# A change to a kernel

A Trainium2 kernel in Tile. Each change is traced through the code before it is run; then its result is given, and at the end why.

## The inputs

From the reference program:

~~~python
D_MODEL = 1024
BATCH = 1
SEQ = 512
DEPTH = 2
GRID_W = 64
CTX_LEN = 256
N_MIXERS = 2
EPS = 1e-6
NA_HEADS = 16
NA_HEAD_DIM = D_MODEL // NA_HEADS
WIN_H = 8
WIN_W = 16
HG_HEADS = 8
HG_EXPAND = 128
HG_FDIM = HG_HEADS * HG_EXPAND
HG_HEAD_V = D_MODEL // HG_HEADS
CHUNK = 64
D_FF = -(-(8 * D_MODEL) // (3 * 256)) * 256
N_NA_LAYERS = (DEPTH + 1) // 2
N_HG_LAYERS = DEPTH // 2
ATT_PATTERNS = ((128, 1), (512, 4), (2048, 16))
N_ATT_GROUPS = 3
ATT_HEADS_PER_GROUP = 4
ATT_HEAD_DIM = 128
ATT_QKV = N_ATT_GROUPS * ATT_HEADS_PER_GROUP * ATT_HEAD_DIM
ATT_OUT = ATT_HEADS_PER_GROUP * ATT_HEAD_DIM
ATT_BLOCK = 128
RET_HEADS = 4
RET_QK_DIM = D_MODEL // RET_HEADS
RET_V_DIM = D_MODEL // RET_HEADS
RET_QK = RET_HEADS * RET_QK_DIM
RET_WIDTH = RET_HEADS * RET_V_DIM
RET_CHUNK = 128
ROPE_BASE = 10000.0
NEG_INF = -1e30
SPLIT_SIZES = (ATT_QKV, ATT_QKV, ATT_QKV, ATT_OUT, RET_QK, RET_QK, RET_WIDTH, RET_WIDTH, D_MODEL, D_MODEL)
IN_WIDTH = sum(SPLIT_SIZES)
def setup_inputs(seed=0):
    out = dict(first_inputs(seed))
    for name, value in second_inputs(seed + 1).items():
        if name != "x":
            out[name + "_2"] = value
    return out
def setup_inputs(seed=0):
    import zlib
    import numpy as np
    out = dict(_drawn_inputs(seed))
    spreads = {}
    factors = {'norm1_g': 5.918,
     'norm2_g': 2.892,
     'na_q_gain': 8.0,
     'na_k_gain': 8.0,
     'na_rpb': 6.495,
     'hg_lower': 4.837,
     'hg_norm_g': 7.287,
     'norm_w_2': 8.0,
     'b_ada_2': 8.0,
     'ret_gn_w_2': 27.793,
     'final_norm_w_2': 33.733}
    for name, (base, spread) in spreads.items():
        noise = np.random.default_rng([zlib.crc32(name.encode()), seed]).standard_normal(out[name].shape)
        drawn = base * np.exp(spread * noise) if base else spread * noise
        out[name] = jnp.asarray(drawn.astype(out[name].dtype))
    for name, factor in factors.items():
        out[name] = (out[name] * factor).astype(out[name].dtype)
    return out
~~~

## The kernel

This version passes the check below. Parts that the changes do not touch are left out, as marked.

~~~python
import math
from contextlib import ExitStack, nullcontext
import numpy as np
import concourse.bass as bass
import concourse.tile as tile
from concourse import mybir
F32 = mybir.dt.float32
F32R = mybir.dt.float32r
BF = mybir.dt.bfloat16
I32 = mybir.dt.int32
U8 = mybir.dt.uint8
AF = mybir.ActivationFunctionType
OP = mybir.AluOpType
AX = mybir.AxisListType
D = 1024
KT = 8
EPS = 1e-6
NEG = -1e30
LAT, CTX = 512, 256
FF = 2816
GW, ROWS = 64, 8
KBASE = (0, 8, 24, 32)
BOFF = (16, 8, 8, 0)
BVAR = (0, 1, 1, 2)
# ... lines 25 to 34 left out
for _ in range(4):
# ... lines 36 to 40 left out
class Acts:
# ... lines 42 to 45 left out
    def row(self, k):
        return [x[:, k, :] for x in self.lat]
    def crow(self, k):
        return [x[k // 4][:, k % 4, :] for x in self.ctx]
    def tok(self, k, t):
        if t < 4:
            return [x[:, k, t * 128:(t + 1) * 128] for x in self.lat]
        return [x[k // 4][:, k % 4, (t - 4) * 128:(t - 3) * 128] for x in self.ctx]
class Prog:
    def __init__(self, ctx, tc, I, out, upto=None, dump=None):
        self.ctx, self.tc, self.nc, self.I, self.out = ctx, tc, tc.nc, I, out
        self.upto, self.dump = upto, dump or {}
        P = lambda name, **k: ctx.enter_context(tc.tile_pool(name=name, **k))
        self.sb = P("sb", bufs=1)
        self.dr = P("dr", bufs=1, space=bass.MemoryType.DRAM)
# ... lines 61 to 63 left out
        self.rows = {}
        self.pending = []
        self.nstat = 0
        self.nacc = 3
    held = ()
    def psum(self):
        return self.tc.tile_pool(name="ps", bufs=1, reuse_waits="tile", space=bass.MemoryType.PSUM)
    def x4(self, name="x"):
        return self.sb.tile([128, 1024], F32, name=name, tag="x4", bufs=6)
    def t2(self, name="t", n=512, dt=F32):
        return self.sb.tile([128, n], dt, name=name, tag="t2", bufs=6)
    def tt(self, tag, bufs, n=512, dt=F32):
        return self.tp.tile([128, n], dt, name=tag, tag=tag, bufs=bufs)
    def acc(self, n=512):
        return self.ps.tile([128, n], F32, name="pacc", tag="acc", bufs=self.nacc)
    def weights(self, srcs, kt, own=None):
        nc = self.nc
        n = sum(s.shape[2] for s in srcs)
        parts = []
        step, big = 512 // n, 1024 // n
        for k in range(0, kt, step):
            if k % big == 0:
                raw = self.sb.tile([128, big, n], F32, name="wraw", tag="wraw", bufs=3)
# ... lines 87 to 96 left out
                hi = self.sb.tile([128, step, n], F32R, name="whi", tag="whi", bufs=6)
# ... lines 98 to 105 left out
    def wcols(self, w, c0, n, k0=0, kt=KT):
        return w[k0 * 128:(k0 + kt) * 128, c0:c0 + n].rearrange("(k p) n -> p k n", p=128)
    def mm3(self, out, lh, rh, first, last):
        nc = self.nc
        nc.tensor.matmul(out, lh[0], rh[0], start=first, stop=False)
        nc.tensor.matmul(out, lh[0], rh[1], start=False, stop=False)
        self.lastmm = nc.tensor.matmul(out, lh[1], rh[0], start=False, stop=last)
    def rsqrt(self, ss, scale, n, name="rs"):
        V = self.nc.vector
        t, r, u = (self.sb.tile([128, n], F32, name=name + x, tag="rs" + x, bufs=4) for x in "mru")
        V.tensor_scalar(t, ss, scale, EPS, op0=OP.mult, op1=OP.add)
        V.tensor_scalar(u.bitcast(I32), t.bitcast(I32), 1, None, op0=OP.logical_shift_right)
        V.tensor_scalar(r.bitcast(I32), u.bitcast(I32), -1.0, float(0x5f3759df), op0=OP.mult, op1=OP.add)
        for _ in range(3):
# ... lines 120 to 141 left out
    def setup(self):
        nc, sb, I = self.nc, self.sb, self.I
        self.cols = sb.tile([128, NCOL], F32, name="cols")
        nc.sync.dma_start(self.cols, I["cols"])
        self.idf = sb.tile([128, 128], F32, name="idf")
# ... lines 147 to 152 left out
        nc.vector.tensor_scalar(self.ones, self.idf, 0.0, 1.0, op0=OP.mult, op1=OP.add)
# ... lines 154 to 164 left out
    def ada_first(self):
        nc, sb, ps = self.nc, self.sb, self.ps
        cc = self.cc = sb.tile([128, 8, 2], F32, name="cc")
        nc.vector.tensor_copy(cc[:, :, 0], self.cact[:, 0, :])
        nc.vector.tensor_copy(cc[:, :, 1], self.cact[:, 1, :])
        sel = sb.tile([128, 2, 2], F32, name="sel")
        nc.gpsimd.memset(sel, 0.0)
        for v in range(2):
            nc.gpsimd.memset(sel[:, v, v:v + 1], 1.0)
        w = self.I["ada_w"][0]
        rows = self.tp.tile([2, 8, 256], F32, name="adarows")
        later = []
        for c in range(8):
            halves = []
            for h in range(2):
                raw = self.tp.tile([128, 4, 256], F32, name="araw", tag="araw", bufs=12)
                nc.sync.dma_start(raw, self.wcols(w, c * 256, 256, 4 * h, 4))
                halves.append(raw)
            raw = lambda k: halves[k // 4][:, k % 4, :]
            out = lambda c, pm: nc.scalar.activation(rows[:, c, :], pm, AF.Copy)
            if c in (1, 3, 5):
                accs = []
                for v in range(2):
                    acc = self.tp.tile([128, 256], F32, name="gacc", tag="gacc", bufs=4)
                    nc.vector.tensor_scalar(acc, raw(0), cc[:, 0, v:v + 1], None, op0=OP.mult)
                    for k in range(1, KT):
                        nc.vector.scalar_tensor_tensor(acc, raw(k), cc[:, k, v:v + 1], acc, op0=OP.mult, op1=OP.add)
                    accs.append(acc)
                later.append((c, accs))
                continue
            pm = ps.tile([2, 256], F32, name="pm", tag="s", bufs=2)
            for k in range(KT):
                nc.tensor.matmul(pm, cc[:, k, :], raw(k), start=(k == 0), stop=(k == KT - 1))
            out(c, pm)
            if c in (4, 6, 7):
                c, accs = later.pop(0)
                pm = ps.tile([2, 256], F32, name="pm", tag="s", bufs=2)
                for v in range(2):
                    nc.tensor.matmul(pm, sel[:, v, :], accs[v], start=(v == 0), stop=(v == 1))
                out(c, pm)
        pc = ps.tile([128, 16, 2], F32, name="pc", tag="s", bufs=2)
        for j in range(16):
            nc.tensor.transpose(pc[:, j, :], rows[:, j // 2, (j % 2) * 128:(j % 2 + 1) * 128], self.idf[0:2, 0:2])
        b = self.col("ada_b0")
        m = sb.tile([128, 2, 16], F32, name="m1")
        A = sb.tile([128, 2, 8], F32, name="A1")
        for v in range(2):
            nc.vector.tensor_add(m[:, v, :], pc[:, :, v], b[:, 0:16])
            nc.vector.scalar_tensor_tensor(A[:, v, :], m[:, v, 8:16], 1.0, self.col("n1_0"), op0=OP.add, op1=OP.mult)
        return A, m[:, :, 0:8]
    def mark(self, label):
        self.marks.append((int(self.nc.get_next_instruction_name().split("-")[1]), label))
def l0_mixer(S):
    with S.psum() as S.ps:
        with S.tc.tile_pool(name="l0s", bufs=1, reuse_waits="tile") as S.tp:
# ... lines 220 to 226 stand in the diff
        with S.tc.tile_pool(name="wo", side="right", bufs=1, reuse_waits="tile") as S.tp:
            l0_out(S)
def ffn(S, l, xs, xout, more):
    nc, sb, I = S.nc, S.sb, S.I
    nt = len(xs)
    n = 128 * nt
    hT = Acts(S, nt == 6)
    for v in range(nt // 3):
        room = iter(("araw", "araw", "gate", "gate"))
        norm_block(S, xs[4 * v:4 * v + 4], *mod_cols(S, "sh2", "sc2", f"n2_{l}", l, v), (hT.row, hT.crow)[v],
                   lambda: halves(S.tp.tile([128, D], F32, name="xn", tag=next(room), bufs=2)),
                   (("au", 4), ("out", 2)) if v == 0 else (("out", 2),))
    wi, wo = I["ffn_w_in"][l], I["ffn_w_out"][l]
    fp, ps = S.tp, S.ps
    gts = []
    jobs = [j for wn, ll, p, vv in more for j in gemv_jobs(S, fp, wn, ll, p, vv, ps, ("gv", 1))]
    every = (len(jobs) + 18) // 19
    late = (1000, 300)[l]
    def dense(f):
        S.mark("ffn_in")
        W = S.weights([S.wcols(wi, f * 128, 128), S.wcols(wi, FF + f * 128, 128)], KT)
        out = [ps.tile([128, 512], F32, name="pau", tag="au", bufs=4) for _ in range(2)]
        for h, k in [(h, k) for k in range(KT) for h in range(2)] if f == 0 else \
                [(h, k) for h in range(2) for k in range(KT)]:
            w = [q[:, h * 128:(h + 1) * 128] for q in W(k)]
            S.mm3(out[h], w, hT.row(k), k == 0, k == KT - 1)
        if nt == 6:
            out.append(ps.tile([128, 512], F32, name="pc", tag="c", bufs=1))
            for h in range(2):
                for k in range(KT):
                    w = [q[:, h * 128:(h + 1) * 128] for q in W(k)]
                    S.mm3(out[2][:, h * 256:(h + 1) * 256], w, hT.crow(k), k == 0, k == KT - 1)
# ... lines 259 to 262 left out
    for gi, gn in enumerate(groups):
        gts = []
        for f in range(f0, f0 + gn):
# ... lines 266 to 270 left out
            if l == 0:
                gv = g[:, 0:512].rearrange("p (r c) -> p c r", r=ROWS)
                nc.vector.tensor_mul(gv, *[x.rearrange("p (c r) -> p c r", r=ROWS) for x in (sa[:, 0:512], pu)])
            else:
                nc.vector.tensor_mul(g[:, 0:512], sa[:, 0:512], pu)
            if nt == 6:
                nc.scalar.activation(sa[:, 512:768], pc[0][:, 0:256], AF.Silu)
                nc.vector.tensor_mul(g[:, 512:768], sa[:, 512:768], pc[0][:, 256:512])
            gh = fp.tile([128, n], F32R, name="gh", tag="gh", bufs=7)
            gl = fp.tile([128, n], F32R, name="gl", tag="gl", bufs=7)
            nc.scalar.activation(gh, g, AF.Copy)
# ... lines 282 to 289 stand in the diff
            gates = [gate_bcast(S, "g2", l, v) for v in range(2 if nt == 6 else 1)]
        last = gi == len(groups) - 1
        Ws = []
        def out_tile(i, h):
            S.mark("ffn_out")
            p = ps.tile([128, 512], F32, name="po", tag="out", bufs=2)
            sl = slice(i * 128, (i + 1) * 128)
            for k in range(gn):
                S.mm3(p, [q[:, sl] for q in gts[k]], Ws[h](k), k == 0, k == gn - 1)
            residual_add(S, ys[i], p, gates[i // 4], h * 512, 512)
        cols = lambda h: S.weights([S.wcols(wo, h * 512, 512, f0, gn)], gn)
# ... lines 301 to 305 left out
        else:
            for h in range(2):
                Ws.append(cols(h))
                for i in range(nt):
                    out_tile(i, h)
        f0 += gn
    return ys
def l0_ffn(S):
    nc = S.nc
    scr = S.dr.tile([LAT, D], F32, name="grid_x")
    for t in range(4):
        nc.sync.dma_start(grid_rows(scr, t), S.xs[t])
    def xout(t):
        if t >= 4:
            return S.xs[t]
# ... lines 321 to 327 stand in the diff
def l1_ffn(S):
    more = [("w_ada_2", l, p, (2,)) for l in range(2) for p in PARTS["w_ada_2"]]
    with S.psum() as S.ps, S.tc.tile_pool(name="ffn", side="right", bufs=1, reuse_waits="tile") as S.tp:
        S.xs = ffn(S, 1, S.xs, lambda t: S.xs[t], more)
PARTS = {"ada_w": ("sh1", "sc1", "g1", "sh2", "sc2", "g2"), "w_ada_2": ("sh", "sc", "g")}
def gemv_jobs(S, pool, wname, layer, part, vecs, ps, tag):
    nc = S.nc
    i = PARTS[wname].index(part)
    w = S.I[wname][layer]
    bias = S.I[{"ada_w": "ada_b", "w_ada_2": "b_ada_2"}[wname]]
    for v in vecs:
        S.rows[part, layer, v] = S.dr.tile([1, D], F32, name=f"row_{part}_{layer}_{v}")
    def step(c):
        S.mark(f"gemv {part}{layer}")
        p0 = S.tc.cur_priority
        S.tc.cur_priority = p0 + S.late
        c0 = i * D + c * 256
        halves = []
        for h in range(2):
            raw = pool.tile([128, 4, 256], F32, name="araw", tag="araw", bufs=2)
            nc.sync.dma_start(raw, S.wcols(w, c0, 256, 4 * h, 4))
            halves.append(raw)
        for v in vecs:
            acc = pool.tile([128, 256], F32, name="gacc", tag="gacc", bufs=1)
            for k in range(KT):
                r, cv = halves[k // 4][:, k % 4, :], S.cact[:, v, k:k + 1]
                if k == 0:
                    nc.vector.tensor_scalar(acc, r, cv, None, op0=OP.mult)
                else:
                    nc.vector.scalar_tensor_tensor(acc, r, cv, acc, op0=OP.mult, op1=OP.add)
            a2 = pool.tile([128, 2, 256], F32R, name="gacc2", tag="gacc2", bufs=4)
            nc.scalar.activation(a2[:, 0, :], acc, AF.Copy)
            nc.vector.tensor_sub(a2[:, 1, :], acc, fr(a2[:, 0, :]))
            S.pending.append((a2, bias[layer:layer + 1, c0:c0 + 256], S.rows[part, layer, v][:, c * 256:(c + 1) * 256],
# ... lines 362 to 396 stand in the diff
    p0 = S.tc.cur_priority
    with S.tc.issue_after(after):
        while S.pending:
            two = [S.pending.pop(0) for _ in S.pending[:2]]
            n = 256 * len(two)
            S.mark("gemv sum")
            S.tc.cur_priority = two[0][3]
            b, r = [pool.tile([1, 512], F32, name=x, tag=x, bufs=1) for x in ("modb", "modrow")]
            pg = ps.tile([128, 512], F32, name="pg", tag=tag[0], bufs=tag[1])
            for i, (a2, bias, _, _) in enumerate(two):
                sl = slice(i * 256, i * 256 + 256)
                nc.sync.dma_start(b[:, sl], bias)
                for j in range(2):
                    nc.tensor.matmul(pg[:, sl], S.ones, a2[:, j, :], start=(j == 0), stop=(j == 1))
            nc.vector.tensor_add(r[:, 0:n], b[:, 0:n], pg[0:1, 0:n])
            for i, x in enumerate(two):
                nc.sync.dma_start(x[2], r[:, i * 256:i * 256 + 256])
    S.tc.cur_priority = p0
def gate_bcast(S, part, layer, v, pool=None, tag="gate", bufs=2):
    g = (pool or S.tp).tile([128, D], F32, name="gate", tag=tag, bufs=bufs)
    r = S.rows[part, layer, v]
    S.nc.sync.dma_start(g, bass.AP(tensor=r.tensor, offset=r.offset, ap=[[0, 128], [1, D]]))
    return g
def mod_cols(S, sh, sc, g, layer, v):
    nc, sb = S.nc, S.sb
    m = sb.tile([128, 2, KT], F32, name="modc", tag="modc", bufs=4)
    for j, part in enumerate((sc, sh)):
        r = S.rows[part, layer, v]
        nc.sync.dma_start(m[:, j, :], bass.AP(tensor=r.tensor, offset=r.offset, ap=[[1, 128], [128, KT]]))
    A = sb.tile([128, KT], F32, name="modA", tag="modA", bufs=4)
    nc.vector.scalar_tensor_tensor(A, m[:, 0, :], 1.0, S.col(g), op0=OP.add, op1=OP.mult)
    return A, m[:, 1, :]
def residual_add(S, x, p, gate, c0, n):
    nc = S.nc
    t = S.t2("rt", n)
    nc.vector.tensor_mul(t, p, gate[:, c0:c0 + n])
    nc.vector.tensor_add(x[:, c0:c0 + n], x[:, c0:c0 + n], t)
def out_product(S, w, tok, xs, gates, own, tags, after=None):
    slots = [i for i in tags for _ in range(i[1])]
    bank = lambda i: S.ps.tile([128, 512], F32, name="pw", tag=slots[i % len(slots)][0], bufs=slots[i % len(slots)][1])
    nt = len(xs)
    ps = [bank(t) for t in range(nt)]
    for k in range(0, KT, 2):
        W = S.weights([S.wcols(w, 0, 512, k, 2)], 2)
        for j in range(2):
            for t in range(nt):
                S.mm3(ps[t], tok(k + j, t), W(j), k + j == 0, k + j == KT - 1)
    for t in range(nt):
        residual_add(S, xs[t], ps[t], gates[t // 4], 0, 512)
    W = S.weights([S.wcols(w, 512, 512)], KT, own)
# ... lines 447 to 455 left out
def norm_block(S, xs, A, sh, rows, room, banks, hold=(), both=False, split=True):
    nc, ps = S.nc, S.ps
# ... lines 458 to 471 left out
        S.held = [acts[i] for i in hold]
    slots = [i for i in banks for _ in range(i[1])]
    pts = []
    for k in range(KT):
# ... lines 476 to 488 left out
        else:
            nc.vector.tensor_scalar(h32, pt, A[:, k:k + 1], sh[:, k:k + 1], op0=OP.mult, op1=OP.add)
# ... lines 491 to 495 left out
def grid_rows(ap, t):
    return bass.AP(tensor=ap.tensor, offset=ap.offset + 16 * t * D, ap=[[D, 16], [GW * D, ROWS], [1, D]])
def l0_out(S):
    nc, sb, ps, I = S.nc, S.sb, S.ps, S.I
    xs = []
    for t in range(6):
        x = S.x4()
        nc.sync.dma_start(x, grid_rows(I["x"][0], t) if t < 4 else I["ctx"][0, (t - 4) * 128:(t - 3) * 128, :])
        xs.append(x)
    gates = [gate_bcast(S, "g1", 0, v) for v in range(2)]
    S.mark("w_o")
    out_product(S, I["na_w_o"][0], S.oR.tok, xs, gates, ("oh", "ol", 8), (("acc", 2), ("s", 2), ("pt", 2)))
    S.xs = xs
def l0_start(S):
    nc, sb, ps, I = S.nc, S.sb, S.ps, S.I
    xs = []
    xg = I["x"][0].rearrange("(r c) d -> c r d", r=ROWS)
    for t in range(4):
        x = S.x4()
        nc.sync.dma_start(x, bass.AP(tensor=xg.tensor, offset=xg.offset + 16 * t * D,
                                     ap=[[D, 16], [GW * D, ROWS], [1, D]]))
        xs.append(x)
    A, sh = S.ada_first()
    for t in range(2):
        x = S.x4()
        nc.sync.dma_start(x, I["ctx"][0, t * 128:(t + 1) * 128, :])
        xs.append(x)
    hT = Acts(S, True)
    for v in range(2):
        norm_block(S, xs[4 * v:4 * v + 4], A[:, v, :], sh[:, v, :], (hT.row, hT.crow)[v],
                   lambda: halves(S.tp.tile([128, D], F32, name="xn", tag="xn", bufs=4)),
                   (("pt", 2), ("acc", 2)) if v == 0 else (("pt", 2),), both=True)
    return hT
def na_heads(S, na, hT, jobs):
    nc, sb, ps, I = S.nc, S.sb, S.ps, S.I
    mask = na.tile([128, 3, 256], BF, name="namask")
    nc.gpsimd.dma_start(mask, I["na_mask"])
    gain = na.tile([128, 2, 64], F32, name="gain")
    for j in range(2):
        src = I["na_k_gain" if j else "na_q_gain"]
        nc.sync.dma_start(gain[:, j, :], bass.AP(tensor=src.tensor, offset=src.offset, ap=[[0, 128], [1, 64]]))
    nc.vector.tensor_scalar(gain[:, 0, :], gain[:, 0, :], -0.125, None, op0=OP.mult)
    w = I["na_w_qkv"][0]
    S.oT = oT = [S.x4(name="oT") for _ in range(6)]
    S.bias = [na.tile([128, 512], F32, name=f"bias{j}") for j in range(2)]
    for x in S.bias:
        nc.gpsimd.memset(x[:, 256:], 0.0)
    QK, V = {}, {}
    S.nturn = {}
    F = Feed()
    chunks = [("qk", 0), ("v", 0)]
    for g in range(4):
        chunks += [("qk", 2 * g + 1), ("v", g + 1), ("qk", 2 * g + 2)]
    chunks = [c for c in chunks if c not in (("v", 4), ("qk", 8))]
    for i, (kind, j) in enumerate(chunks):
        if kind == "v":
            v_feed(S, F, na, hT, w, j, V)
        else:
            qk_feed(S, F, na, hT, w, j, gain, QK)
        if 0 < i < len(chunks) - 1:
            for n in range(NA_JOBS[i] if jobs else 0):
# ... lines 557 to 562 stand in the diff
            tail += x[0]
    units = F.sequence()
    total = sum(u[0] for u in units)
    done = 0.0
    def fill(goal):
        nonlocal done
        while units and done + units[0][0] / 2 <= goal:
            done += units[0][0]
            units.pop(0)[1]()
    cells = [(h, b) for h in range(16) for b in range(6)]
    st = {}
    fill(NA_HEAD)
    with S.tc.manual_schedule(engines=NA_ENG):
        fill(NA_HEAD + NA_AHEAD)
        rate = (total - tail - done) / NA_STEPS
        base = done
        def upto(x):
            fill(base + rate * x if x < NA_STEPS else total - tail + tail * (x - NA_STEPS) / (95 - NA_STEPS) + 0.01)
        cell = lambda x: cells[x] if 0 <= x < 96 else None
        for g in range(-1, 100):
# ... lines 583 to 585 left out
            if cell(g + 1):
                h, b = cells[g + 1]
                assert S.nturn[h // 2] == 12, (g, h)
                if b == 0:
                    wide = na.tile([128, 384], F32, name="wide", tag="wide", bufs=2)
                    nc.sync.dma_start(wide, I["rpb_w"][h])
                    st["wide"] = wide
                st[g + 1] = {}
                na_scores(S, na, st, g + 1, h, b, QK[h // 2][h % 2], mask)
            if cell(g - 3):
                na_store(S, st.pop(g - 3), *cells[g - 3], oT)
            upto(g + NA_S[0])
            if cell(g - 1):
                na_turn(S, st[g - 1], *cells[g - 1])
            if cell(g + 1):
                na_max(S, st[g + 1], *cells[g + 1])
            upto(g + NA_S[1])
            if cell(g + 1):
                na_exp(S, st[g + 1], *cells[g + 1])
            if cell(g - 2):
                h = cells[g - 2][0]
                assert cells[g - 2][1] or len(V[h // 4][1]) == 3, g
                na_values(S, st[g - 2], *cells[g - 2], V[h // 4])
            if cell(g - 1):
                na_copy(S, st[g - 1], *cells[g - 1])
            if 84 <= g < 91:
                split_rows(S, S.oR, oT, g - 84)
            upto(g + NA_S[2])
            if cell(g + 1):
                na_scale(S, st[g + 1])
            upto(g + 1)
        fill(1e9)
    split_rows(S, S.oR, oT, 7)
NA_ENG = {mybir.EngineType.PE, mybir.EngineType.DVE}
# ... lines 620 to 626 stand in the diff
NA_VB = 18
NA_S = (0.25, 0.6, 1.0)
class Feed:
    def __init__(self):
        self.units, self.late, self.t = [], [], 0.0
    def pe(self, cost, fn):
        self.units.append((self.t, len(self.units), cost, fn))
        self.t += cost
    def then(self, lag, fn, cost=0.0):
        self.late.append((self.t + lag, len(self.units) + len(self.late), cost, fn))
    def sequence(self):
        out, late = [], sorted(self.late, key=lambda x: x[:2])
        for t, _, cost, fn in self.units:
            while late and late[0][0] <= t:
                out.append(late.pop(0)[2:])
            out.append((cost, fn))
        return out + [x[2:] for x in late]
def feed_weights(S, F, src, me):
    def load(h):
        raw = me["raw", h] = S.sb.tile([128, 4, 256], F32, name="wraw", tag="wraw", bufs=3)
        o = 0
        for x in src:
            S.nc.sync.dma_start(raw[:, :, o:o + x.shape[2]], x[:, 4 * h:4 * h + 4, :])
            o += x.shape[2]
    def high(j):
        S.mark("wsplit")
        hi = S.sb.tile([128, 2, 256], F32R, name="whi", tag="whi", bufs=6)
        lo = S.sb.tile([128, 2, 256], F32R, name="wlo", tag="wlo", bufs=6)
        me[j] = hi, lo
        S.nc.scalar.activation(hi, me["raw", j // 2][:, 2 * (j % 2):2 * (j % 2) + 2, :], AF.Copy)
    def low(j):
        S.mark("wsplit")
        S.nc.vector.tensor_sub(me[j][1], me["raw", j // 2][:, 2 * (j % 2):2 * (j % 2) + 2, :], fr(me[j][0]))
    for h in range(2):
        F.then(NA_W[0], lambda h=h: load(h))
    for j in range(4):
        F.then(NA_W[1 + j], lambda j=j: high(j))
        F.then(NA_W[1 + j] + NA_WL, lambda j=j: low(j))
# ... lines 665 to 667 left out
def v_feed(S, F, na, hT, w, g, V):
    nc, ps = S.nc, S.ps
    me = {}
    W = feed_weights(S, F, [S.wcols(w, 2 * D + g * 256, 256)], me)
    V[g] = [None] * 6, []
# ... lines 673 to 696 left out
def qk_feed(S, F, na, hT, w, pr, gain, QK):
    nc, ps = S.nc, S.ps
    me = {}
    W = feed_weights(S, F, [S.wcols(w, pr * 128, 128), S.wcols(w, D + pr * 128, 128)], me)
# ... lines 701 to 743 left out
    def turn(tt, u, hh):
        S.mark(f"turn t{tt}")
        if tt + u + hh == 0:
            QK[pr] = [na.tile([128, 3, LAT + CTX], F32R, name="qk", tag="qk", bufs=4) for _ in range(2)]
        sl = slice((2 * tt + u) * 128, (2 * tt + u + 1) * 128)
# ... lines 749 to 751 left out
        nc.scalar.activation(QK[pr][hh][:, :, sl], fr(pt), AF.Copy)
        S.nturn[pr] = S.nturn.get(pr, 0) + 1
    for tt in range(3):
        for u in range(2):
            for kh in range(4):
                F.pe(0.64, lambda a=(tt, u, kh): unit(*a))
        for lag, fn in zip(NA_LAGS, (gains, sums, norm, highs, lows)):
            F.then(lag, lambda a=(fn, tt): a[0](a[1]))
        for u in range(2):
            for hh in range(2):
                F.then(NA_LAGS[5] + NA_GAP * (2 * u + hh), lambda a=(tt, u, hh): turn(*a), 0.2)
def split_rows(S, oR, oT, pr):
    nc = S.nc
    S.mark("osplit")
    for ts, (hi, lo) in ((range(4), oR.row(pr)), (range(4, 6), oR.crow(pr))):
        pt = S.acc(128 * len(ts))
        for i, t in enumerate(ts):
            nc.tensor.transpose(pt[:, i * 128:(i + 1) * 128], oT[t][:, pr * 128:(pr + 1) * 128], S.idf)
        nc.scalar.activation(hi, pt, AF.Copy)
        nc.vector.tensor_sub(lo, pt, fr(hi))
def na_scores(S, na, st, g, h, b, qk, mask):
    nc, ps, sb = S.nc, S.ps, S.sb
# ... lines 774 to 778 left out
    for j in range(2):
        kk = qk[:, 1 + j, :]
        if lat:
            k0 = KBASE[b] * 8
            rhs = bass.AP(tensor=kk.tensor, offset=kk.offset + k0, ap=[kk.ap[0], [LAT - k0, 2], [1, 256]])
        else:
            rhs = kk[:, LAT:]
        nc.tensor.matmul(s, q, rhs, start=(j == 0), stop=(j == 1))
    me = st[g]
    me.update(s=s, p=S.t2("p", n), mx=sb.tile([128, 4], F32, name="mx", tag="mx", bufs=7))
    if lat:
        if b == 0 or BVAR[b] != BVAR[b - 1]:
            S.bias.reverse()
            o = BOFF[b] * 8
            nc.gpsimd.tensor_sub(S.bias[0][:, 0:256], mask[:, BVAR[b], :], st["wide"][:, o:o + 256])
        me["bias"] = S.bias[0]
def na_max(S, me, h, b):
    V, s, mn = S.nc.vector, me["s"], me["mx"][:, 2:3]
    S.mark(f"att{h}.{b}")
    if b < 4:
        V.tensor_tensor_reduce(s, s, me["bias"], 1.0, -NEG, OP.add, OP.min, mn)
    else:
        V.tensor_reduce(mn, s, axis=AX.X, op=OP.min)
def na_exp(S, me, h, b):
    S.mark(f"att{h}.{b}")
    S.nc.scalar.activation(me["p"], me["s"], AF.Exp, scale=-1.0, bias=me["mx"][:, 2:3], accum_out=me["mx"][:, 3:4])
def na_scale(S, me):
    S.mark("attscale")
    r = me["mx"][:, 3:4]
    S.nc.vector.reciprocal(r, r)
def na_turn(S, me, h, b):
    nc = S.nc
    S.mark(f"att{h}.{b}")
    nk = 4 if b < 4 else 2
    pt = S.ps.tile([128, nk, 128], F32, name="pt", tag="pt", bufs=2)
    for j in range(nk):
        nc.tensor.transpose(pt[:, j, :], me["p"][:, j * 128:(j + 1) * 128], S.idf)
    me["pt"] = pt
def na_copy(S, me, h, b):
# ... lines 818 to 820 left out
    me["pT"] = pT = S.t2("pT", nk * 128).rearrange("p (a b) -> p a b", a=nk)
    if b % 2:
        nc.scalar.activation(pT, pt, AF.Copy)
    else:
        nc.vector.tensor_copy(pT, pt)
def na_values(S, me, h, b, V):
# ... lines 827 to 829 left out
    vt, vs = V
# ... lines 831 to 842 left out
def view(t, off, dims):
    return bass.AP(tensor=t.tensor, offset=t.offset + off, ap=[t.ap[0]] + [list(d) for d in dims])
def l1_mixer(S):
    nc, sb, I = S.nc, S.sb, S.I
    S.nacc = 2
    with S.psum() as S.ps:
        hT = Acts(S, True)
        with S.tc.tile_pool(name="hgn", side="right", bufs=1, reuse_waits="tile") as S.tp:
            for v in range(2):
# ... lines 852 to 855 left out
                if v == 0:
                    W = S.weights([S.wcols(I["hg_w_in"][0], D, 256)], KT)
        S.xs = S.xs[:4]
        with S.tc.tile_pool(name="hg", bufs=1, reuse_waits="tile") as S.tp:
# ... lines 860 to 862 left out
        with S.tc.tile_pool(name="hgo", side="right", bufs=1, reuse_waits="tile") as S.tp:
            hg_out(S)
def hg_heads(S, hT, W):
    nc, sb, hp, I = S.nc, S.sb, S.tp, S.I
# ... lines 867 to 871 left out
    for pr in range(4):
        V = hg_v(S, hT, w, pr, W)
# ... lines 874 to 876 left out
        on = []
# ... lines 878 to 882 left out
    S.oR = oR = Acts(S, False)
# ... lines 884 to 891 left out
def hg_v(S, hT, w, pr, W):
    S.mark("hg_v")
    nc = S.nc
    if pr:
        W = S.weights([S.wcols(w, D + pr * 256, 256)], KT)
    vt = []
    if pr == 0:
        for t in range(2):
            vt.append(S.tp.tile([128, 2, 256], F32, name="v", tag="v", bufs=6))
        ps = [S.ps.tile([128, 256], F32, name="pv", tag=tag, bufs=2) for tag in ("acc", "acc", "lv", "lv")]
# ... lines 902 to 915 left out
def hg_qg(S, hT, w, c0, tag):
    nc = S.nc
    S.mark("hg_qg")
    W = S.weights([S.wcols(w, c0, 256)], KT)
# ... lines 920 to 930 left out
def hg_head(S, hT, w, h, V, lb, om, masks, q, reads):
    nc, sb, hp, ps = S.nc, S.sb, S.tp, S.ps
# ... lines 933 to 935 left out
    W = S.weights([S.wcols(w, (4 - d) * D + h * 128, 128) for d in range(2)], KT)
# ... lines 937 to 949 left out
        for sl, pp in ((slice(0, 512), p), (slice(512, 768), pcd)):
# ... lines 951 to 1001 left out
    for i0 in range(0, 10, 4):
        part = order[i0:i0 + 4]
# ... lines 1004 to 1030 left out
    nc.vector.tensor_reduce(ss, sq, axis=AX.X, op=OP.add)
    rs = S.rsqrt(ss, 1.0 / 128, 4)
    on = S.tt("on", 2).rearrange("p (a b) -> p a b", a=4)
# ... lines 1034 to 1044 left out
    nc, sb, I = S.nc, S.sb, S.I
# ... lines 1046 to 1048 left out
QA, KA, VA, ZA, QR, KR, VR, ZR, GA, GR = (0, 1536, 3072, 4608, 5120, 6144, 7168, 8192, 9216, 10240)
def b2_tables(S):
    nc, tp, I = S.nc, S.tp, S.I
    S.bmask = tp.tile([128, 512], BF, name="bmask")
    nc.gpsimd.dma_start(S.bmask, I["at_mask"])
    cs = S.x4(name="cossin")
    S.cos, S.sin = cs[:, 0:LAT], cs[:, LAT:]
    S.mark("tables")
    p0 = S.tc.cur_priority
    S.tc.cur_priority = p0 + 3000
    pi = S.t2("pos", LAT, I32)
    src = I["positions_2"]
    nc.sync.dma_start(pi, bass.AP(tensor=src.tensor, offset=src.offset, ap=[[0, 128], [1, LAT]]))
# ... lines 1062 to 1065 left out
    for scale in (1024.0, 1.0):
        k = S.t2("turns")
        nc.vector.tensor_scalar(k, a, 1.0 / (2 * math.pi * scale), big, op0=OP.mult, op1=OP.add)
        nc.vector.tensor_scalar(k, k, big, None, op0=OP.subtract)
        for c in TWO_PI:
            nc.vector.scalar_tensor_tensor(a, k, -c * scale, a, op0=OP.mult, op1=OP.add)
# ... lines 1072 to 1074 left out
    nc.vector.tensor_scalar(c, c, -1.0, math.pi / 2, op0=OP.mult, op1=OP.add)
    nc.scalar.activation(c, c, AF.Sin)
    nc.scalar.activation(a, a, AF.Sin)
    S.tc.cur_priority = p0
def b2(S):
    with S.psum() as S.ps, S.tc.tile_pool(name="b2", bufs=1, reuse_waits="tile") as S.tp:
        S.nacc = 3
# ... lines 1082 to 1085 left out
def b2_norm(S, l):
    mods = mod_cols(S, "sh", "sc", f"nw_{l}", l, 2)
    H = Acts(S, False)
    scr = S.dr.tile([LAT, D], F32, name=f"x_{l}")
    for t in range(4):
        S.nc.sync.dma_start(scr[t * 128:(t + 1) * 128, :], S.xs[t])
    room = iter((("Ah", 3), ("Al", 3)) * 3 + (("z", 2),) * 2)
    norm_block(S, S.xs, *mods, H.row,
               lambda: [S.tp.tile([128, LAT], F32, name="xn", tag=t, bufs=n) for t, n in (next(room), next(room))],
               (("acc", 3), ("t", 1)), HOLD_B2 if l == 0 else ())
    return H, scr
def dense(S, W, H, j):
    p = S.acc()
    for k in range(KT):
        S.mm3(p, [x[:, j * 128:(j + 1) * 128] for x in W(k)], H.row(k), k == 0, k == KT - 1)
# ... lines 1101 to 1106 stand in the diff
            for t in range(4):
                S.mm3(ps[t], H.tok(k, t), W(k), k == 0, k == KT - 1)
        for t in range(4):
            S.nc.scalar.activation(V[0][:, t, :], ps[t], AF.Copy)
        return V[0]
    for t2 in range(2):
        p = S.acc()
# ... lines 1114 to 1121 stand in the diff
        if parts:
            S.nc.vector.tensor_sub(V[1][:, sl, :], p, fr(V[0][:, sl, :]))
    return V if parts else V[0]
def part_tiles(S, which, bufs=4):
    return [S.tp.tile([128, LAT], F32R, name=which + x, tag=which + x, bufs=bufs) for x in "hl"]
def b2_layer(S, l):
    I = S.I
    w = I["w_in_2"][l]
    H, scr = b2_norm(S, l)
    if l == 0:
        b2_tables(S)
    yA, early = [], []
    vs = lambda h, g: dense_v(S, S.weights([S.wcols(w, VA + g * 512 + h * 128, 256)], KT), H, classes=(g > 0),
                              rows=(h + g == 0))
    nexts = (lambda: [b2_qk(S, H, w, 1, g) for g in (0, 1)], lambda: [vs(2, 0)] + [b2_qk(S, H, w, 2, g) for g in (0, 1)],
             lambda: [b2_qk(S, H, w, 3, g) for g in (0, 1)],
             lambda: [b2_rotated(S, H, w, 0, x, c) for x, c in (("q", QR), ("k", KR))])
    V = None
    for h in range(4):
        if h % 2 == 0:
            S.mark("b2_v")
            V = [early.pop(0)] if early else [vs(h, 0)]
            V += [vs(h, g) for g in (1, 2)]
            yA.append([S.x4(name="yA").bitcast(F32R).rearrange("p (a n) -> p a n", a=2) for _ in range(2)])
        early = b2_attend(S, H, w, h, V, [y[:, h % 2, :] for y in yA[-1]], early, nexts[h])
    yR, finish = [], None
    for h in range(4):
        y, finish = b2_retain(S, H, w, l, h, early if h == 0 else [], finish)
# ... lines 1150 to 1152 left out
    M = b2_merge(S, H, w, l, ya, yR)
    b2_out(S, l, M, scr)
def b2_qk(S, H, w, h, g):
    nc = S.nc
    S.mark("b2_qk")
    W = S.weights([S.wcols(w, QA + g * 512 + h * 128, 128), S.wcols(w, KA + g * 512 + h * 128, 128)], KT)
    out = []
    for j, name in enumerate("qk"):
        p = dense(S, W, H, j)
        hi, lo = parts = part_tiles(S, name)
        if g:
            p = p.rearrange("p (j r) -> p r j", r=4)
            hi, lo = [x.rearrange("p (r j) -> p r j", r=4) for x in parts]
        nc.scalar.activation(hi, p, AF.Copy)
# ... lines 1167 to 1169 left out
def b2_attend(S, H, w, h, V, y, first, between):
    nc, ps, tp, sb = S.nc, S.ps, S.tp, S.sb
# ... lines 1172 to 1176 left out
    c0 = (h % 2) * 128
    sc = 128 ** -0.5
    X = tp.tile([128, 2, 2, 4, 2], F32, name="stats", tag="stats", bufs=2)
    nm = tp.tile([128, 2, 4], F32, name="bnm", tag="bnm", bufs=2)
    P = [[], []]
    for lay in range(2):
        for i in range(4):
            S.mark("b2_att")
            s = ps.tile([128, 512], F32, name="s", tag="s", bufs=2)
            if lay == 0:
# ... lines 1187 to 1190 left out
                s, mask = s[:, 0:n], S.bmask[:, 256 - n:256]
                pr = lambda x: x[:, 0:n]
            else:
# ... lines 1194 to 1197 left out
                s, mask = pr(s)[:, :, i % 2 * 128:i % 2 * 128 + 128], pr(S.bmask[:, 256:512])
# ... lines 1199 to 1201 left out
            if i % 2 == 0:
                both = tp.tile([128, 512], F32, name="P", tag="yh", bufs=8)
# ... lines 1204 to 1261 left out
def b2_rotated(S, H, w, h, name, c0):
    nc = S.nc
    S.mark("b2_rqk")
    W = S.weights([S.wcols(w, c0 + h * 256, 256)], KT)
# ... lines 1266 to 1277 left out
def b2_retain(S, H, w, l, h, early, before):
    nc, ps, tp, sb, I = S.nc, S.ps, S.tp, S.sb, S.I
    if h % 2 == 0:
        S.decay = S.x4(name="decay")
# ... lines 1282 to 1288 left out
    V = dense_v(S, S.weights([S.wcols(w, VR + h * 256, 256)], KT), H, parts=True)
    S.mark("b2_zr")
    W = S.weights([S.wcols(w, ZR + h * 256, 256)], KT)
# ... lines 1292 to 1314 left out
    for i0 in (0, 2):
        o = ps.tile([128, 2, 256], F32, name="o", tag="o", bufs=2)
        st = tp.tile([128, 2, 6], F32, name="st", tag="st", bufs=2)
# ... lines 1318 to 1326 left out
        on = S.t2("on")
# ... lines 1328 to 1331 left out
    def finish():
        S.mark("b2_ret")
        gn = S.col(f"gn_{l}")
        for i0, on in zip((0, 2), ons):
# ... lines 1336 to 1340 left out
            for f in range(2):
                sl = slice(i0 * 128, i0 * 128 + 256)
# ... lines 1343 to 1348 left out
def b2_merge(S, H, w, l, ya, yR):
    nc, tp, I = S.nc, S.tp, S.I
    M = []
    for j in range(8):
        S.mark("b2_merge")
        W = S.weights([S.wcols(w, GA + j * 128, 128), S.wcols(w, GR + j * 128, 128)], KT)
# ... lines 1355 to 1373 left out
    nc, I = S.nc, S.I
    S.xs = []
# ... lines 1376 to 1380 left out
    after = b2_final(S) if l == 1 else None
# ... lines 1382 to 1384 left out
def b2_final(S):
# ... lines 1386 to 1388 left out
    nc.sync.dma_start(g, bass.AP(tensor=src.tensor, offset=src.offset, ap=[[0, 128], [1, D]]))
    def tile(t):
        S.mark("final")
        x = S.xs[t]
        y = S.tp.tile([128, LAT], F32, name="sq", tag="Ah", bufs=3)
        r = S.row_rstd(x, [y, y])
        for i in range(2):
            sl = slice(i * 512, i * 512 + 512)
            nc.vector.scalar_tensor_tensor(x[:, sl], x[:, sl], r, g[:, sl], op0=OP.mult, op1=OP.mult)
            nc.sync.dma_start(S.out[0, t * 128:(t + 1) * 128, sl], x[:, sl])
    return tile
def build(ctx, tc, I, out, upto=None, dump=None):
    S = Prog(ctx, tc, I, out, upto, dump)
# ... lines 1402 to 1404 left out
        if S.upto and S.upto[0] in ("na", phase.__name__):
            break
    return S
def _columns(inp):
    c = lambda a: np.ascontiguousarray(np.asarray(a, np.float32).reshape(-1, 128).T)
    parts = [c(inp["c"]), c(inp["c_ctx"]), c(inp["c_2"]), c(inp["ada_b"][0]), c(inp["ada_b"][1]),
# ... lines 1411 to 1414 left out
    return np.ascontiguousarray(np.concatenate(parts, axis=1))
# ... lines 1416 to 1421 left out
        for row in range(8):
            out[:, c, row] = z[:, 7 - row:15 - row, 16 - c - 1:16 - c - 1 + 48].transpose(0, 2, 1)
    return np.ascontiguousarray(out.reshape(r.shape[0], 128, 384))
def _na_mask():
    m = np.full((16, 8, 3, 32, 8), -NEG, np.float32)
    for v, b in enumerate((0, 1, 3)):
        for c in range(16):
            col = 16 * b + c
            st = min(max(col - 8, 0), 48) - KBASE[b]
# ... lines 1431 to 1436 left out
def _theta():
    half = 128
# ... lines 1439 to 1442 left out
    return np.where(np.concatenate(ok, axis=1), 0.0, NEG).astype(np.float32)
# ... lines 1444 to 1461 left out
def kernel(**inputs):
# ... lines 1463 to 1466 left out
    I = {k: nc.dram_tensor(k, v.shape, mybir.dt.from_np(v.dtype), kind="ExternalInput").ap()
# ... lines 1468 to 1474 left out
~~~

## The check

Each version is built for the chip and then run in the instruction-level simulator with its race detector on. The run must end, and the outputs must be finite and agree with the reference within bounds. A version can fail by a data race, a semaphore race, a deadlock, NaN or inf, wrong values, a read of memory that it has not written, or a refusal by the build. The simulator fills memory that was never written with NaN and refuses most reads of bytes that still belong to an earlier tile. Tile gives a tile its slot at its first write; tiles of one tag take their slots in the order in which the code first writes them, while other ready work may be reordered; a deadlock over slots is found when the kernel is built.

## Change 1, to the kernel above

~~~diff
--- before.py
+++ after.py
@@ -220,7 +220,8 @@
             hT = l0_start(S)
         with S.tc.tile_pool(name="na", bufs=1, reuse_waits="tile") as na:
             S.nacc = 2
-            jobs = [j for part in ("g1", "sh2", "sc2") for j in gemv_rows(S, na, "ada_w", 0, part, S.ps, ("gv", 1))]
+            S.gvpool = na
+            jobs = gemv_rows(S, "ada_w", 0, ("g1", "sh2", "sc2", "g2"))
             na_heads(S, na, hT, jobs)
         if S.upto and S.upto[0] == "na":
             return
@@ -282,8 +283,8 @@
             nc.vector.tensor_sub(gl, g, fr(gh))
             gts.append((gh, gl))
             gemv_flush(S, fp, ps, ("gv", 1), out_mm.ins)
-            S.late = 0 if f < 2 and more[0][2] == "g2" else late
-            for j in jobs[:2 if S.late == 0 else every]:
+            S.late = late
+            for j in jobs[:every]:
                 jobs.pop(0)()
         if ys is None:
             ys = [xout(t) for t in range(nt)]
@@ -321,7 +322,7 @@
         x = S.x4()
         nc.sync.dma_start(x, scr[t * 128:(t + 1) * 128, :])
         return x
-    more = [("ada_w", 0, "g2", (0, 1)), ("ada_w", 1, "sh1", (0, 1)), ("ada_w", 1, "sc1", (0, 1))]
+    more = [("ada_w", 1, "sh1", (0, 1)), ("ada_w", 1, "sc1", (0, 1))]
     more += [("ada_w", 1, p, (0,)) for p in ("g1", "sh2", "sc2", "g2")]
     with S.psum() as S.ps, S.tc.tile_pool(name="ffn", bufs=1, reuse_waits="tile") as S.tp:
         S.xs = ffn(S, 0, S.xs, xout, more)
@@ -362,35 +363,46 @@
                               S.tc.cur_priority))
         S.tc.cur_priority = p0
     return [lambda c=c: step(c) for c in range(4)]
-def gemv_rows(S, pool, wname, layer, part, ps, tag):
-    nc = S.nc
-    i = PARTS[wname].index(part)
+def gemv_rows(S, wname, layer, parts):
+    nc, ps = S.nc, S.ps
     w = S.I[wname][layer]
     bias = S.I[{"ada_w": "ada_b", "w_ada_2": "b_ada_2"}[wname]]
-    rows = S.dr.tile([2, D], F32, name=f"row_{part}_{layer}")
-    for v in range(2):
-        S.rows[part, layer, v] = rows[v:v + 1, :]
-    def half(me, c, h):
+    pg = ps.tile([128, 512], F32, name="pg", tag="gv", bufs=1)
+    nc.vector.memset(pg[:, 0:256], 0.0)
+    sel = S.sb.tile([128, 2], F32, name="sel4")
+    nc.vector.tensor_reduce(sel, S.idf.rearrange("p (j v) -> p v j", j=4)[:, 0:2, :], axis=AX.X, op=OP.add)
+    todo = []
+    def half(part, c, h):
         S.mark(f"gemv {part}{layer}")
-        c0 = i * D + c * 256
-        if h == 0:
-            me["p"] = ps.tile([128, 256], F32, name="pg", tag=tag[0], bufs=tag[1])
-        pg = me["p"]
-        raw = pool.tile([128, 4, 256], F32, name="araw", tag="araw", bufs=2)
+        c0 = PARTS[wname].index(part) * D + c * 256
+        raw = S.gvpool.tile([128, 4, 256], F32, name="araw", tag="araw", bufs=2)
         nc.sync.dma_start(raw, S.wcols(w, c0, 256, 4 * h, 4))
         for k in range(4):
-            nc.tensor.matmul(pg[0:2, :], S.cc[:, 4 * h + k, :], raw[:, k, :], start=(4 * h + k == 0),
-                             stop=(4 * h + k == 7))
+            nc.tensor.matmul(pg[32 * k:32 * k + 2, 0:256], S.cc[:, 4 * h + k, :], raw[:, k, :], start=(h == 0),
+                             stop=(h == 1))
         if h:
-            b = S.t2("modb", 256)[0:2, :]
+            b, x = S.t2("modb", 256)[0:2, :], S.t2("modx", 256)
             nc.sync.dma_start(b, bass.AP(tensor=bias.tensor, offset=bias.offset + layer * 6 * D + c0,
                                          ap=[[0, 2], [1, 256]]))
-            nc.vector.tensor_add(b, b, pg[0:2, :])
-            nc.sync.dma_start(rows[:, c * 256:(c + 1) * 256], b)
+            nc.scalar.activation(x, pg[:, 0:256], AF.Copy)
+            todo.append((part, c, b, x))
+    def total():
+        part, c, b, x = todo.pop(0)
+        S.mark(f"gemv {part}{layer}")
+        nc.tensor.matmul(pg[0:2, 256:512], sel, x, start=True, stop=True)
+        nc.vector.tensor_add(b, b, pg[0:2, 256:512])
+        nc.sync.dma_start(S.rows2[part][:, c * 256:(c + 1) * 256], b)
+    S.rows2 = {}
     out = []
-    for c in range(4):
-        me = {}
-        out.append([(1.7, lambda a=(me, c, h): half(*a)) for h in range(2)])
+    for part in parts:
+        rows = S.rows2[part] = S.dr.tile([2, D], F32, name=f"row_{part}_{layer}")
+        for v in range(2):
+            S.rows[part, layer, v] = rows[v:v + 1, :]
+        for c in range(4):
+            out.append([(0.55, lambda a=(part, c, h): half(*a)) for h in range(2)])
+            if len(out) > 1:
+                out[-1].append((0.5, total))
+    out[-1].append((0.5, total))
     return out
 def gemv_flush(S, pool, ps, tag, after):
     nc = S.nc
@@ -557,6 +569,7 @@
                 for x in jobs.pop(0):
                     F.pe(*x)
     tail = 0.0
+    F.t += 9.0
     for j in jobs:
         for x in j:
             F.pe(*x)
@@ -620,7 +633,7 @@
 NA_LAGS = (0.3, 0.8, 2.6, 3.0, 3.8, 5.2)
 NA_GAP = 1.0
 NA_TAIL = 6
-NA_JOBS = (0, 0, 0, 0, 1, 0, 0, 0, 1, 0, 0, 0, 0)
+NA_JOBS = (0, 0, 0, 0, 1, 1, 0, 1, 1, 0, 1, 0, 0)
 NA_STEPS = 75
 NA_AHEAD = 9.5
 NA_HEAD = 31.5
@@ -1101,6 +1114,20 @@
     return p
 def dense_v(S, W, H, classes=False, parts=False, rows=False):
     V = [S.sb.tile([128, 4, 256], F32R if parts else F32, name="V", tag="hC", bufs=4) for _ in range(1 + parts)]
+    if classes:
+        d = S.dr.tile([LAT, 256], F32, name=f"v_{S.nstat}")
+        S.nstat += 1
+        vn = S.x4(name="vn").rearrange("p (t c) -> p t c", t=4)
+        for t2 in range(2):
+            p = S.acc()
+            for u in range(2):
+                for k in range(KT):
+                    S.mm3(p[:, u * 256:(u + 1) * 256], H.tok(k, 2 * t2 + u), W(k), k == 0, k == KT - 1)
+            sl = slice(2 * t2, 2 * t2 + 2)
+            S.nc.scalar.activation(vn[:, sl, :], p.rearrange("p (a b) -> p a b", a=2), AF.Copy)
+            S.nc.sync.dma_start(d[256 * t2:256 * t2 + 256, :].rearrange("(t p) c -> p t c", p=128), vn[:, sl, :])
+        S.nc.sync.dma_start(V[0], d.rearrange("(j r) c -> j r c", r=4))
+        return V[0]
     if rows:
         ps = [S.ps.tile([128, 256], F32, name="pv", tag=tag, bufs=2) for tag in "ssoo"]
         for k in range(KT):
@@ -1114,8 +1141,7 @@
         for u in range(2):
             t = 2 * t2 + u
             for k in range(KT):
-                lh = [x[:, t::4] for x in H.row(k)] if classes else H.tok(k, t)
-                S.mm3(p[:, u * 256:(u + 1) * 256], lh, W(k), k == 0, k == KT - 1)
+                S.mm3(p[:, u * 256:(u + 1) * 256], H.tok(k, t), W(k), k == 0, k == KT - 1)
         p = p.rearrange("p (a b) -> p a b", a=2)
         sl = slice(2 * t2, 2 * t2 + 2)
         S.nc.scalar.activation(V[0][:, sl, :], p, AF.Copy)
~~~

### Trace

1. The hunks in order.
- H1 `l0_mixer`: sets `S.gvpool = na`; one `gemv_rows` call for four parts, 16 jobs instead of 12.
- H2 `ffn`: `S.late = late`, `every` jobs each trip.
- H3 `l0_ffn`: `g2` of layer 0 leaves `more`.
- H4 `gemv_rows`: one PSUM tile `pg` [128,512], tag "gv", for the whole phase; a memset; `sel` [128,2]; matmuls into partitions 32k:32k+2; ScalarE copy to `x` (tag "t2"); a deferred `total`.
- H5 `F.t += 9.0` before the tail jobs.
- H6 `NA_JOBS`: five jobs in the chunk loop instead of two.
- H7, H8 `dense_v`: the `classes` case goes through an "x4" tile `vn` and a DRAM tile `d`.

2. H4, operands and bytes of `pg`. [128,512] F32 is 2048 bytes per partition, one bank, as the old 256-wide tile was after padding. `nc.vector.memset(pg[:, 0:256], 0.0)` is a 4-byte VectorE write to PSUM, which is legal. The matmul outputs start at partitions 0, 32, 64, 96, with K=128, M=2, N=256, both operands fp32. The Trainium skill, "TensorE: Matmul & The Clock Gate", lists 0/32/64/96 as tile positions taken from the output's start partition, and a measured 4×4 packing uses the fourth. It also carries a remark about a bug in quadrant 3 of the XBUS table, so a small doubt about k=3 remains. All four are column tiles on the same rows. `activation(x, pg[:, 0:256], AF.Copy)` reads 128 partitions: eight written by matmuls, 120 by the memset, so no unwritten byte is read.

3. H4, `sel`. `idf` viewed as "p (j v) -> p v j" with j=4 has v=32, column = 32j+v. Slicing v to 0:2 and summing over j gives sel[p,v] = 1 for p = v, 32+v, 64+v, 96+v. `matmul(pg[0:2, 256:512], sel, x)` therefore adds the four partial rows per vector; the zero rows contribute nothing. Quadrant k holds k-tiles k and 4+k, so all eight are summed. `idf` is allocated in `setup` and `S.cc` is written in `ada_first`, both before `gemv_rows`. `tensor_add(b, b, pg[0:2, 256:512])` takes one PSUM input.

4. H4, written-bits. The Trainium skill, "PSUM — Partial Sum Buffer", states that a starting matmul clears the bits of the whole bank on the quadrants it writes. `total` has `start=True` on quadrant 0 of the same bank. Can it fall between h=0 and h=1 of a job and turn the k=0 accumulation into an overwrite? Program order per job n is half0(n), half1(n), total(n−1): `out[-1].append((0.5, total))` puts it after both halves. All three are `F.pe` units, which `sequence` keeps in order. `NA_ENG` puts PE under `manual_schedule`, and the first job comes at chunk 4, well past `NA_HEAD` = 31.5 (one qk chunk is 24×0.64 = 15.4). Only the final `total` and half0 of the next job clear bits, and each half0 has `start=(h == 0)` per quadrant. half0(n+1) overwrites bytes that the copy of job n reads, a tracked hazard on one tile. The values hold.

5. `todo` bookkeeping. Job 0: half1 pushes x0, no total. Job 1 pushes x1, pops x0. Job 15 pushes x15, pops x14, and the extra `total` pops x15. That is 16 pushes and 16 pops, and each entry carries its own `part` and `c`.

6. H5, H6, job count. The chunk list has 2+12−2 = 12 entries; jobs are taken for i = 1..10. `NA_JOBS` is 1 at i = 4, 5, 7, 8, 10, five jobs; 11 remain for the tail, with cost 11×1.6+0.5 = 18.1. `F.t += 9.0` only moves pending late units ahead of the tail. `fill(1e9)` runs every unit that is left.

7. Slots of "t2" (`bufs=6`). New residents are `b` and `x` of job n, live from half1(n) until total(n−1+1), which comes after the next job. In the chunk loop that next job is a whole chunk later, or two chunks (i=5 to i=7, i=8 to i=10). Before, `b` was released within its own half. How many do the attention cells hold? In trip g the order is: `na_exp` writes p(g+1), `na_values(g−2)` reads pT(g−2), `na_copy` writes pT(g−1). p(g−1) was released by `na_turn` earlier in the trip. At the write of p(g+1), live are p(g), pT(g−2), then p(g+1): 3. At pT(g−1): p(g), p(g+1), pT(g−1): 3, with pT(g−2) freed by PE matmuls earlier in order. With b(n), x(n): 5 of 6. The allocator takes slots from a free pool, so long-lived tiles do not by themselves block a ring.

8. The peak at half1(n+1). Live then: b(n), x(n), the attention tiles at a fill point, and the new b(n+1), x(n+1). At `upto(g + NA_S[0])` and `upto(g + NA_S[1])`: p(g) and pT(g−2) are live, p(g−1) until its turn. At the first point that is p(g−1), p(g), pT(g−2): 3. After `na_copy`, at `upto(g + NA_S[2])`: p(g), p(g+1), pT(g−1): 3. At the second point: 2. With 3, the sum is 3+2+2 = 7, above 6.

9. Does 7 block for ever? Suppose half1(n+1) runs at the `NA_S[2]` fill. b(n+1) takes slot six by its DMA. x(n+1) waits for a release. Candidates: b(n), x(n) need total(n), the next unit on PE. total(n) reads x(n) only and writes `pg[0:2, 256:512]`, in the bank that the copy into x(n+1) reads earlier in program order. A ScalarE read and a PE write on the same bank and quadrant must be ordered, and Tile serializes such a pair in program order, so total(n) waits for the blocked copy. p(g) is freed by `na_turn` and pT(g−1) by `na_values` in trip g+1, both on PE behind total(n) in the manual order when total(n) lands in the same fill. With `NA_S[2]` = 1.0 that fill spans 0.4 of the rate and the next one at 0.25 also precedes the turn, so total(n), at cost 0.5, precedes `na_turn` there. The cycle closes. If half1 falls at the first fill and total after `na_turn(g−1)`, p(g−1) is freed and the job passes; at the second fill the sum is 6. Fifteen jobs meet this peak, the 11 tail jobs back to back over about 20 trips, and 65% or more of each trip's fill sits at points with 3 live tiles. The qk and v feeds, whose lines are left out, can only add "t2" users.

10. H7, slots of "x4" (`bufs=6`). In `b2_layer`, `yA` takes 2 tiles at h=0 and 2 more at h=2, and `cossin` takes 1. At h=2, `vs(2, 1)` and `vs(2, 2)` run before the second pair is written: cossin + 2 yA + `vn` = 4, after `S.xs` is stored to `scr` and normed. `vn` is released after its two stores. Within 6 slots.

11. H7, values. `d.rearrange("(j r) c -> j r c", r=4)` gives V[0][j, r] = token 4j+r, equal to the old `x[:, t::4]`. Rows 0:256 and 256:512 of `d` are written before the read, on a tracked DRAM tile. The two groups in `p` run one after the other on disjoint columns, so the second start clears bits of a finished group only.

12. H2, H3. `more` for layer 0 gives 6 parts × 4 = 24 jobs, `every` = (24+18)//19 = 2, done in 12 trips. `S.rows["g2", 0, v]` is now filled by `gemv_rows` in the earlier phase, before `gate_bcast` reads it.

13. Weighing. Values, initialisation and the `dense_v` path close. The open fault is the "t2" peak of 7 against 6 slots at half1, which blocks when half1 and `total` fall before the next `na_turn`; exact positions depend on costs in lines left out, but many jobs are exposed. It would be found at build. The partition-96 output is a lesser possibility of refusal. The forecast is a deadlock.

Verdict before the run: it deadlocks (chance of passing: 36 in 100).

### Result

The version deadlocked.

~~~text
DeadlockException: Deadlock detected!
Tile x_7456 (needed by I-7457, InstDMACopy from kernel.py::515) is waiting for a slot of tag 'x4' of pool 'sb' (bufs=6); all of that tag's slots are held by oT_489, oT_490, oT_491, oT_492, oT_493, oT_494.
Tile wide_5743 (needed by I-5744, InstDMACopy from kernel.py::604) is waiting for a slot of tag 'wide' (without tag= or offset=, a tile's tag is its name) of pool 'na' (bufs=2); all of that tag's slots are held by wide_4945, wide_5337.
Tile wraw_5537 (needed by I-5538, InstDMACopy from kernel.py::662) is waiting for a slot of tag 'wraw' (without tag= or offset=, a tile's tag is its name) of pool 'sb' (bufs=3); all of that tag's slots are held by wraw_4504, wraw_5059, wraw_5062.
Tile whi_5295 (needed by I-5297, InstActivation from kernel.py::669) is waiting for a slot of tag 'whi' (without tag= or offset=, a tile's tag is its name) of pool 'sb' (bufs=6); all of that tag's slots are held by whi_4557, whi_4638, whi_4802, whi_4833, whi_5133, whi_5197.
Tile modx_4788 (needed by I-4790, InstActivation from kernel.py::387) is waiting for a slot of tag 't2' of pool 'sb' (bufs=6); all of that tag's slots are held by modb_4174, modb_4787, modx_4175, pT_4766, p_4647, p_4723.
Tile araw_6505 (needed by I-6506, InstDMACopy from kernel.py::379) is waiting for a slot of tag 'araw' (without tag= or offset=, a tile's tag is its name) of pool 'na' (bufs=2); all of that tag's slots are held by araw_5798, araw_5828.
If the tiles on a line above must be live at the same time, raise bufs= for their tag or give some of them another tag.
  line 1496, in kernel: with tile.TileContext(nc) as tc:
~~~

## Trying a fix

Steps 8 and 9 found this: `modx_4788` is the seventh "t2" tile, behind `modb_4174`, `modx_4175`, `modb_4787`, `pT_4766`, `p_4647` and `p_4723`. A repair can lower the peak; both 256-column halves of one job fit one 512-column slot, without added SBUF.

~~~diff
--- before.py
+++ after.py
@@ -382,5 +382,6 @@
                              stop=(h == 1))
         if h:
-            b, x = S.t2("modb", 256)[0:2, :], S.t2("modx", 256)
+            bx = S.t2("modbx")
+            b, x = bx[0:2, 256:512], bx[:, 0:256]
             nc.sync.dma_start(b, bass.AP(tensor=bias.tensor, offset=bias.offset + layer * 6 * D + c0,
                                          ap=[[0, 2], [1, 256]]))
~~~

Two jobs overlapping now hold two "t2" slots; with three attention tiles that makes five of six, so the copy into `x` no longer waits for `total`. The slot size is unchanged, and `b` and `x` use disjoint columns, each written before it is read. Left-out "t2" users could still fill the sixth slot. Another fault may have been hidden, in the new feed timing, the partition-96 output or `dense_v`. Passing is more likely than not. Chance of passing: 73 in 100.

The patched version passed the check.

The run confirms that one "t2" tile per job clears the deadlock; the patched version was not run on a chip. The patch cures the fault and keeps the deferred `total`. It gives up separate release: the columns of `x` stay held until the store of `b`. Another place to mend is `total`, where `b` could be allocated and loaded. No run tested the `dense_v` or timing hunks alone, and the left-out "t2" users stay uncounted.

## Why change 1 failed

The rule comes from the code and the message: "t2" tiles share `bufs=6` slots, and a slot returns only after its tile's last user.

In the kernel before the change, `modb` was filled, added and stored within one half, needing no later unit. The message does not name the edge that closes the cycle; likely it is the bank order between the blocked copy and `total`, and the other waiting tags are likely downstream.

On a chip. The build stops while the instructions are being ordered, so no program exists and nothing reaches a chip.

The trace in hindsight. The forecast was right. Step 8 decided it, and its count matches the holders listed; step 9 gave the likely cycle.

Step 4, "Only the final `total` and half0 of the next job clear bits", is false if it means only the last of them: all 16 `total` matmuls have `start=True`; each follows completed halves, so values hold. Step 9, "total(n) reads x(n) only", is false: its matmul also reads `sel`.

Step 9's "about 20 trips" follows from the printed `95 - NA_STEPS` = 20, but the placement of `total` before `na_turn` rested on unit costs in left-out lines and a guess. The patched version keeps the partition-96 output, so build and simulator accept it; on a chip, not run.

To carry over. When a change defers a tile's last reader past the allocation of the next tile of the same shared tag, add both generations to the other users' live tiles at each point where the allocation can fall, and compare with `bufs`. If the sum exceeds it, check whether every releasing instruction is ordered behind the blocked write.
